# A change to a kernel

A Trainium2 kernel in Tile for eight cores. Each change is traced through the code before it is run; then its result is given, and at the end why.

## The reference

~~~python
import math
import jax, jax.numpy as jnp
from jax import lax
import numpy as np
D_MODEL = 1024
BATCH = 1
SEQ = 1024
DEPTH = 1
DEC_BATCH = 1
DEC_SEQ = 1024
PAST_LEN = 128
MIX_W = D_MODEL
POOL_W = MIX_W // 2
N_POOL = 4
POOL_GROUP = POOL_W // N_POOL
POOL_WINDOWS = (2, 4, 8, 16)
HEAD_DIM = 64
N_HEADS = (MIX_W - POOL_W) // HEAD_DIM
N_KV = 2
GROUP = N_HEADS // N_KV
Q_W = N_HEADS * HEAD_DIM
KV_W = N_KV * HEAD_DIM
IN_W = POOL_W + Q_W + 2 * KV_W
AX_DIM = HEAD_DIM // 2
ROPE_THETA = 10000.0
GRID_W = 64
Q_BLOCK = 128
D_FF = ((8 * D_MODEL // 3 + 255) // 256) * 256
PLE_DIM = 256
EPS = 1e-6
kernel_name = "hybrid_pool_gqa_axial_encoder"
def rms_norm(x, g):
    xf = x.astype(jnp.float32)
    y = xf * lax.rsqrt(jnp.mean(xf * xf, axis=-1, keepdims=True) + EPS)
    return (y * g.astype(jnp.float32)).astype(x.dtype)
def axial_rope_tables(seq):
    rows = seq // GRID_W
    row = jnp.repeat(jnp.arange(rows, dtype=jnp.float32), GRID_W)
    col = jnp.tile(jnp.arange(GRID_W, dtype=jnp.float32), rows)
    inv = 1.0 / (ROPE_THETA ** (jnp.arange(0, AX_DIM, 2, dtype=jnp.float32) / AX_DIM))
    ang = jnp.concatenate([row[:, None] * inv, col[:, None] * inv], axis=-1)
    return jnp.cos(ang), jnp.sin(ang)
def apply_rope(x, cos, sin):
    xf = x.astype(jnp.float32).reshape(*x.shape[:-1], HEAD_DIM // 2, 2)
    x0, x1 = xf[..., 0], xf[..., 1]
    c = cos[None, :, None, :]
    s = sin[None, :, None, :]
    out = jnp.stack([x0 * c - x1 * s, x0 * s + x1 * c], axis=-1)
    return out.reshape(x.shape).astype(x.dtype)
def pool_mixer(u, pool_w, pool_scale):
    B, S, _ = u.shape
    uf = u.astype(jnp.float32).reshape(B, S, N_POOL, POOL_GROUP)
    cs = jnp.concatenate([jnp.zeros((B, 1, N_POOL, POOL_GROUP), jnp.float32),
                          jnp.cumsum(uf, axis=1)], axis=1)
    t = jnp.arange(S)
    outs = []
    for g, w in enumerate(POOL_WINDOWS):
        lo = jnp.clip(t - w // 2, 0, S - 1)
        hi = jnp.clip(t + (w - 1 - w // 2), 0, S - 1)
        win = cs[:, hi + 1, g] - cs[:, lo, g]
        cnt = (hi - lo + 1).astype(jnp.float32)[None, :, None]
        outs.append(win / cnt - uf[:, :, g])
    m = jnp.stack(outs, axis=2).astype(u.dtype)
    y = jnp.einsum('bsgc,gcd->bsgd', m, pool_w)
    return y.reshape(B, S, POOL_W) * pool_scale
def block_attention(q, k, v):
    B, S, _, _ = q.shape
    nblk = S // Q_BLOCK
    scale = 1.0 / math.sqrt(HEAD_DIM)
    qb = q.reshape(B, nblk, Q_BLOCK, N_KV, GROUP, HEAD_DIM).transpose(1, 0, 2, 3, 4, 5)
    def one_block(qblk):
        s = jnp.einsum('bqkgd,bskd->bkgqs', qblk, k, preferred_element_type=jnp.float32) * scale
        p = jax.nn.softmax(s, axis=-1).astype(v.dtype)
        return jnp.einsum('bkgqs,bskd->bqkgd', p, v)
    o = lax.map(one_block, qb)
    return o.transpose(1, 0, 2, 3, 4, 5).reshape(B, S, Q_W)
def encoder_layer(x, p, ln_mix_pre, ln_mix_post, w_in, pool_w, pool_scale, q_norm, k_norm, w_out,
                  ln_ffn_pre, ln_ffn_post, w_gate, w_up, w_down, w_ple_proj, w_ple_gate, b_ple_gate):
    B, S, _ = x.shape
    cos, sin = axial_rope_tables(S)
    h = rms_norm(x, ln_mix_pre)
    z = h @ w_in
    u = z[..., :POOL_W]
    q = z[..., POOL_W:POOL_W + Q_W].reshape(B, S, N_HEADS, HEAD_DIM)
    k = z[..., POOL_W + Q_W:POOL_W + Q_W + KV_W].reshape(B, S, N_KV, HEAD_DIM)
    v = z[..., POOL_W + Q_W + KV_W:].reshape(B, S, N_KV, HEAD_DIM)
    pool_out = pool_mixer(u, pool_w, pool_scale)
    q = apply_rope(rms_norm(q, q_norm), cos, sin)
    k = apply_rope(rms_norm(k, k_norm), cos, sin)
    attn_out = block_attention(q, k, v)
    mix = jnp.concatenate([pool_out, attn_out], axis=-1) @ w_out
    x = x + rms_norm(mix, ln_mix_post)
    h = rms_norm(x, ln_ffn_pre)
    f = (jax.nn.silu(h @ w_gate) * (h @ w_up)) @ w_down
    x = x + rms_norm(f, ln_ffn_post)
    e = p @ w_ple_proj
    g = jax.nn.sigmoid((x @ w_ple_gate + b_ple_gate).astype(jnp.float32)).astype(x.dtype)
    return x + e * g
def setup_float32(seed: int = 0) -> dict:
    key = jax.random.key(0)
    ks = jax.random.split(key, 24)
    f32 = jnp.float32
    def nrm(k, shape, scale):
        return jax.random.normal(k, shape, f32) * scale
    def gain(k, shape):
        return 1.0 + 0.05 * jax.random.normal(k, shape, f32)
    return {
        "x_prompt": nrm(ks[0], (BATCH, SEQ, D_MODEL), 1.0),
        "x_sample": nrm(ks[1], (DEC_BATCH, DEC_SEQ, D_MODEL), 1.0),
        "p_prompt": nrm(ks[2], (DEPTH, BATCH, SEQ, PLE_DIM), 1.0),
        "p_sample": nrm(ks[3], (DEPTH, DEC_BATCH, DEC_SEQ, PLE_DIM), 1.0),
        "ln_mix_pre": gain(ks[4], (DEPTH, D_MODEL)),
        "ln_mix_post": gain(ks[5], (DEPTH, D_MODEL)),
        "w_in": nrm(ks[6], (DEPTH, D_MODEL, IN_W), D_MODEL ** -0.5),
        "pool_w": nrm(ks[7], (DEPTH, N_POOL, POOL_GROUP, POOL_GROUP), POOL_GROUP ** -0.5),
        "pool_scale": gain(ks[8], (DEPTH, POOL_W)),
        "q_norm": gain(ks[9], (DEPTH, HEAD_DIM)),
        "k_norm": gain(ks[10], (DEPTH, HEAD_DIM)),
        "w_out": nrm(ks[11], (DEPTH, MIX_W, D_MODEL), MIX_W ** -0.5),
        "ln_ffn_pre": gain(ks[12], (DEPTH, D_MODEL)),
        "ln_ffn_post": gain(ks[13], (DEPTH, D_MODEL)),
        "w_gate": nrm(ks[14], (DEPTH, D_MODEL, D_FF), D_MODEL ** -0.5),
        "w_up": nrm(ks[15], (DEPTH, D_MODEL, D_FF), D_MODEL ** -0.5),
        "w_down": nrm(ks[16], (DEPTH, D_FF, D_MODEL), D_FF ** -0.5),
        "w_ple_proj": nrm(ks[17], (DEPTH, PLE_DIM, D_MODEL), PLE_DIM ** -0.5),
        "w_ple_gate": nrm(ks[18], (DEPTH, D_MODEL, D_MODEL), D_MODEL ** -0.5),
        "b_ple_gate": nrm(ks[19], (DEPTH, D_MODEL), 0.02),
    }
def reference_float32(x_prompt, x_sample, p_prompt, p_sample, ln_mix_pre, ln_mix_post, w_in, pool_w, pool_scale,
              q_norm, k_norm, w_out, ln_ffn_pre, ln_ffn_post, w_gate, w_up, w_down,
              w_ple_proj, w_ple_gate, b_ple_gate):
    def trunk(x, p):
        for i in range(DEPTH):
            x = encoder_layer(x, p[i], ln_mix_pre[i], ln_mix_post[i], w_in[i], pool_w[i], pool_scale[i],
                              q_norm[i], k_norm[i], w_out[i], ln_ffn_pre[i], ln_ffn_post[i],
                              w_gate[i], w_up[i], w_down[i], w_ple_proj[i], w_ple_gate[i], b_ple_gate[i])
        return x
    y_prompt = trunk(x_prompt, p_prompt)
    y_sample = trunk(x_sample, p_sample)
    return (y_prompt, y_sample)
_drawn_inputs = setup_float32
def setup_float32(seed=0):
    import zlib
    import numpy as np
    out = dict(_drawn_inputs(seed))
    spreads = {}
    factors = {'q_norm': 8.0, 'k_norm': 8.0, 'b_ple_gate': 29.053}
    for name, (base, spread) in spreads.items():
        noise = np.random.default_rng([zlib.crc32(name.encode()), seed]).standard_normal(out[name].shape)
        drawn = base * np.exp(spread * noise) if base else spread * noise
        out[name] = __import__('jax').numpy.asarray(drawn.astype(out[name].dtype))
    for name, factor in factors.items():
        out[name] = (out[name] * factor).astype(out[name].dtype)
    return out
def setup_inputs():
    return {k: jnp.asarray(v).astype(jnp.bfloat16) for k, v in setup_float32(0).items()}
def reference(**inputs):
    out = reference_float32(**{k: v.astype(jnp.float32) for k, v in inputs.items()})
    return jax.tree.map(lambda v: v.astype(jnp.bfloat16), out)
~~~

## The kernel

This version passes the check below. Parts that the changes do not touch are left out, as marked.

~~~python
import contextlib
import types
import numpy as np
import concourse.bass as bass
import concourse.tile as tile
from concourse import mybir
from concourse.libnrt import PhysicalAddress, get_dma_mask_from_physical, logical_to_physical_core_id
from concourse.libnrt import TRN2_NUM_CORES_PER_NODE as NODE
BF = mybir.dt.bfloat16
F16 = mybir.dt.float16
F32 = mybir.dt.float32
ALU = mybir.AluOpType
ACT = mybir.ActivationFunctionType
AX = mybir.AxisListType
_SHARD = ("core_a", "core_b", "hbm")
EPS = 1e-6
WINDOWS = (2, 4, 8, 16)
MSCALE = 256.0
def input_shard_spec():
    return {
        "p_prompt": (None, None, _SHARD, None),
        "p_sample": (None, None, _SHARD, None),
    }
def _tables():
# ... lines 25 to 27 left out
    inv = (1.0 / (np.float32(10000.0) ** (np.arange(0, 32, 2, dtype=np.float32) / np.float32(32)))).astype(np.float32)
    ang = np.concatenate([row[:, None] * inv, col[:, None] * inv], axis=-1).astype(np.float32)
    c, s = np.cos(ang), np.sin(ang)
    rope = np.zeros((1024, 128), np.float32)
# ... lines 32 to 37 left out
    for g, w in enumerate(WINDOWS):
        lo = np.clip(t - w // 2, 0, 1023)
        hi = np.clip(t + (w - 1 - w // 2), 0, 1023)
        cnt[:, g, :] = (1.0 / (hi - lo + 1)).reshape(8, 128)
    mask = np.ones((8, 32), np.float32)
    mask[0, 0:8] = 0
    mask[0, 16:24] = 0
# ... lines 45 to 47 left out
def _route(logical, node_id_4):
    phys = [logical_to_physical_core_id(lg, node_id_4, trn_type="TRN2") for lg in (logical, logical - logical % 8)]
    return phys[1], get_dma_mask_from_physical(*phys)
def routes(arm):
    lg, node = arm.logical % NODE, arm.node_id_4
    first = lg - lg % 8
    total = sum(bin(_route(first + r, node)[1]).count("1") for r in range(1, 8))
    return (*_route(lg, node), total)
SAME_ARMS = [_route(lg, 0) for lg in range(NODE)] == [_route(lg, 1) for lg in range(NODE)]
def kernel(tc, ins, outs):
# ... lines 58 to 63 left out
    id16_d = nc.inline_tensor(np.eye(128, dtype=np.float16), name="ident_tab")
    xs = [ins["x_prompt"], ins["x_sample"]]
    ps = [ins["p_prompt"], ins["p_sample"]]
    w_in, w_out = ins["w_in"][0], ins["w_out"][0]
    w_gate, w_up, w_down = ins["w_gate"][0], ins["w_up"][0], ins["w_down"][0]
    w_pg, w_pp = ins["w_ple_gate"][0], ins["w_ple_proj"][0]
    ET = mybir.EngineType
    with contextlib.ExitStack() as stack, (
        tc.sbuf_pool(name="wr", bufs=8)) as wr, (
        tc.sbuf_pool(name="cst", bufs=1)) as cst, (
        tc.sbuf_pool(name="act", bufs=1)) as act, (
        tc.sbuf_pool(name="tmp", bufs=2)) as tmp, (
        tc.psum_pool(name="ps", bufs=1)) as ps_pool, (
        tc.manual_schedule(engines={ET.PE, ET.SP, ET.Activation, ET.DVE, ET.Pool})):
        ph1 = stack.enter_context(contextlib.ExitStack())
        p1 = ph1.enter_context(tc.sbuf_pool(name="p1", bufs=1))
        def pbank(shape, dt=F32, tag="st", bufs=3):
            return ps_pool.tile(shape, dt, name="ps_" + tag, tag=tag, bufs=bufs)
        phS = stack.enter_context(contextlib.ExitStack())
        psS = phS.enter_context(tc.psum_pool(name="psS", bufs=1))
        def pbig(shape, dt=F32):
            return psS.tile(shape, dt, name="ps_s", tag="s", bufs=2)
        w_in_r = w_in.rearrange("(ko p) n -> p ko n", p=128)
        wkv = wr.tile([128, 4096], BF, name="wr", tag="wr")[:, 0:2048].rearrange("p (a n) -> p a n", n=256)
        nc.scalar.dma_start(out=wkv[:, 0:4, :], in_=w_in_r[:, 0:4, 1024:1280])
        id16 = cst.tile([128, 128], F16, name="id16")
        nc.gpsimd.dma_start(out=id16[:], in_=id16_d[:, :])
        g8 = cst.tile([8, 3, 128], BF, name="g8")
        nc.gpsimd.dma_start(out=g8[:, 0, :], in_=ins["ln_mix_pre"][0].rearrange("(a b) -> a b", a=8))
        pid = nc.partition_id()
        warm = cst.tile([128, 512], BF, name="warm")
        nc.vector.memset(warm[:], 0.0)
        bple = cst.tile([128, 1024], BF, name="bple")
        nc.gpsimd.memset(bple[:], 0.0)
        wps = pbig([128, 2, 512])
        for i in range(8):
            nc.tensor.matmul(wps[:, 0, :], lhsT=warm[:, 0:128], rhs=warm[:], start=True, stop=True)
        nc.scalar.preload_act_table(ACT.Exp)
        x_sb = act.tile([128, 2, 1024], BF, name="x_sb")
        for t in range(2):
            nc.sync.dma_start(out=x_sb[:, t, :], in_=xs[t][0, bass.ds(pid * 128, 128), :])
        nc.sync.dma_start(out=wkv[:, 4:8, :], in_=w_in_r[:, 4:8, 1024:1280])
        qkn = cst.tile([128, 2, 64], BF, name="qkn")
        nc.scalar.dma_start(out=qkn[:, 0, :], in_=ins["k_norm"][0].partition_broadcast(128))
        rope = cst.tile([128, 128], F32, name="rope")
        nc.scalar.dma_start(out=rope[:], in_=rope_d[bass.ds(pid * 128, 128), :])
        xh_sb = tmp.tile([128, 1024], BF, name="xh_sb", tag="h", bufs=2)[0:32, :]
# ... lines 111 to 113 left out
        for t in range(2):
            nc.gpsimd.dma_start(out=xh_sb[t * 16:t * 16 + 8, :], in_=xs[t][0, bass.ds(left, 8), :])
            nc.gpsimd.dma_start(out=xh_sb[t * 16 + 8:t * 16 + 16, :], in_=xs[t][0, bass.ds(right, 8), :])
        hmask = cst.tile([32, 1], F32, name="hmask")
        nc.gpsimd.dma_start(out=hmask[:], in_=mask_d[bass.ds(pid * 32, 32), :])
        def wtile(src, ncols, pool=None, bufs=None):
            pool = pool or wr
            t_ = pool.tile([128, 4096], BF, name="wr", tag="wr")
            v = t_[:, 0:src.shape[1] * ncols].rearrange("p (a n) -> p a n", n=ncols)
            d = nc.sync.dma_start(out=v, in_=src)
            return v, d
        kaug = p1.tile([65, 8, 2, 2, 128], F16, name="kaug")
        icnt = p1.tile([128, 4, 128], F16, name="icnt")
        nc.sync.dma_start(out=qkn[:, 1, :], in_=ins["q_norm"][0].partition_broadcast(128))
        wq = wr.tile([128, 4096], BF, name="wr", tag="wr").rearrange("p (a n) -> p a n", n=512)
        for q in range(4):
            nc.sync.dma_start(out=wq[:, 2 * q:2 * q + 2, :], in_=w_in_r[:, 2 * q:2 * q + 2, 512:1024])
        nc.sync.dma_start(out=kaug[64:65].rearrange("o r g t k -> o (r g t k)"), in_=ones_d[:, :])
        p_sb = p1.tile([128, 2, 256], BF, name="p_sb")
        nc.sync.dma_start(out=g8[:, 1, :], in_=ins["ln_ffn_pre"][0].rearrange("(a b) -> a b", a=8))
        nc.sync.dma_start(out=g8[0:4, 2, :], in_=ins["pool_scale"][0].rearrange("(a b) -> a b", a=4))
        wu, _ = wtile(w_in_r[:, :, 0:512], 512)
        ones = cst.tile([128, 128], F16, name="ones")
        nc.vector.memset(ones[:], 1.0)
        mhalf = cst.tile([128, 8], F32, name="mhalf")
        nc.vector.memset(mhalf[:], -0.5)
        vaug = p1.tile([128, 8, 2, 2, 65], BF, name="vaug")
        mine_v = p1.tile([128, 2, 2, 65], BF, name="mine_v")
        nc.vector.memset(mine_v[:, :, :, 64:65], 1.0)
        negid = cst.tile([128, 128], BF, name="negid")
        nc.vector.tensor_scalar(out=negid[:], in0=id16[:], scalar1=-1.0 / MSCALE, scalar2=None, op0=ALU.mult)
        idb = cst.tile([128, 128], BF, name="idb")
        nc.vector.tensor_copy(idb[:], id16[:])
        def vtile():
            return tmp.tile([128, 16], F32, name="var", tag="var", bufs=4)
        def sstile():
            return tmp.tile([128, 2], F32, name="ss", tag="ss", bufs=6)
        def square(src, acc, parts=128):
            junk = tmp.tile([128, 1024], BF, name="junk", tag="junk", bufs=1)[0:parts, 0:src.free_size()]
            nc.scalar.activation(junk, src, ACT.Square, accum_out=acc)
        def power(v, parts=128, n=1):
            r = tmp.tile([128, 8], F32, name="rstd", tag="rstd", bufs=6)[0:parts, 0:n]
            nc.gpsimd.tensor_tensor(out=r, in0=v, in1=mhalf[0:parts, 0:n], op=ALU.pow)
            return r
        def mean_eps(ss, eps):
            v = vtile()
            nc.vector.tensor_scalar(out=v[:, 0:1], in0=ss[:, 0:1], scalar1=1.0 / 1024, scalar2=eps, op0=ALU.mult, op1=ALU.add)
            nc.vector.scalar_tensor_tensor(out=v[:, 1:2], in0=ss[:, 1:2], scalar=1.0 / 1024, in1=v[:, 0:1], op0=ALU.mult, op1=ALU.add)
            return v[:, 1:2]
        hT = p1.tile([128, 8, 2, 144], F16, name="hT")
        gT = cst.tile([128, 3, 8], F32, name="gT")
        def gain_ps(i, n):
            pg8 = pbank([128, n], BF)
            nc.tensor.transpose(pg8[:], g8[0:n, i, :], idb[0:n, 0:n])
            return pg8
        def x_T(t):
            pt = [pbank([128, 4, 128], BF) for _ in range(2)]
            for k in range(8):
                nc.tensor.transpose(pt[k // 4][:, k % 4, :], x_sb[:, t, k * 128:(k + 1) * 128], idb[:])
            for hf in range(2):
                ks = slice(hf * 4, hf * 4 + 4)
                if hf and not t:
                    for k in range(4, 8):
                        nc.scalar.activation(hT[:, k, t, 8:136], pt[1][:, k - 4, :], ACT.Copy, scale=gT[:, 0, k:k + 1])
                else:
                    nc.vector.tensor_tensor(out=hT[:, ks, t, 8:136], in0=pt[hf][:], in1=gT[:, 0, ks].unsqueeze(2).to_broadcast([128, 4, 128]), op=ALU.mult)
        nc.vector.tensor_copy(gT[:, 0, :], gain_ps(0, 8)[:])
# ... lines 181 to 185 left out
        def table(i, sc):
            C = cst.tile([128, 64], F32, name=f"C{i}")
            S = cst.tile([128, 64], F32, name=f"S{i}")
            gn = qkn[:, i, :]
            nc.vector.scalar_tensor_tensor(out=C[:], in0=gn, scalar=sc, in1=rope[:, 0:64], op0=ALU.mult, op1=ALU.mult)
            gp = gn.rearrange("p (i two) -> p i two", two=2)
            Sv = S[:].rearrange("p (i two) -> p i two", two=2)
            rv = rope[:, 64:128].rearrange("p (i two) -> p i two", two=2)
            for a in range(2):
                nc.vector.scalar_tensor_tensor(out=Sv[:, :, a], in0=gp[:, :, 1 - a], scalar=sc, in1=rv[:, :, a], op0=ALU.mult, op1=ALU.mult)
            return C, S
        tab_k = table(0, 1.0)
        tab_q = table(1, 0.125)
        epsx = cst.tile([128, 2], F32, name="epsx")
        vx = vtile()[:, 0:2]
        nc.vector.tensor_scalar(out=vx, in0=ssx[:], scalar1=1.0 / 1024, scalar2=EPS, op0=ALU.mult, op1=ALU.add)
        nc.vector.tensor_scalar(out=epsx[:], in0=vx, scalar1=EPS, scalar2=None, op0=ALU.mult)
        rx = power(vx, n=2)
        scratch = []
        for _ in range(2):
            a = p1.tile([128, 4, 2, 144], F32, name="a", tag="a", bufs=2)
            flat = a[:].rearrange("p g t e -> p (g t e)")
            scratch += [flat[:, i * 256:(i + 1) * 256] for i in range(4)]
        def rtile(n):
            if n == 256 and scratch:
                return scratch.pop(0)
            return tmp.tile([128, 512], F32, name="t2k", tag="t2k", bufs=5)[:, 0:n]
        def rope_square(src, na, nb):
            n = na * nb
            sq = rtile(n * 64)
            nc.scalar.activation(sq[:, 0:n * 64].rearrange("p (a b d) -> p a b d", a=na, d=64), src, ACT.Square)
            return sq
        def rope_norm(src, sq, nb, tab, eps, out):
            V = nc.vector
            C, S = tab
# ... lines 221 to 223 left out
            ss = tmp.tile([128, 16], F32, name="ssh", tag="ssh", bufs=3)
# ... lines 225 to 227 left out
            def v4(t_):
                return t_.rearrange("p (a b d) -> p a b d", a=2, d=64)
            def h4(ap, a):
                return ap.rearrange("p a b (i two) -> p a b i two", two=2)[:, :, :, :, a]
            def bc(ap, shape):
                return ap.unsqueeze(1).unsqueeze(1).to_broadcast(shape)
            def red():
                V.tensor_reduce(out=ss[:, 0:n], in_=sq[:, 0:n * 64].rearrange("p (h d) -> p h d", d=64), axis=AX.X, op=ALU.add)
            def var():
                V.scalar_tensor_tensor(out=v.rearrange("p (a b) -> p a b", a=2), in0=ss[:, 0:n].rearrange("p (a b) -> p a b", a=2),
                                       scalar=1.0 / 64, in1=eps.unsqueeze(2).to_broadcast([128, 2, nb]), op0=ALU.mult, op1=ALU.add)
            def pw():
                st.y = power(v, n=n)
            def cos():
                V.tensor_tensor(out=v4(t1), in0=src, in1=bc(C[:], sh), op=ALU.mult)
            def sin(a):
                V.tensor_tensor(out=h4(v4(t2), a), in0=h4(src, 1 - a), in1=bc(S2[:, :, a], [128, 2, nb, 32]), op=ALU.mult)
            def add():
                V.tensor_tensor(out=t1, in0=t1, in1=t2, op=ALU.add)
            def fin():
                V.tensor_tensor(out=out, in0=v4(t1), in1=st.y.rearrange("p (a b) -> p a b", a=2).unsqueeze(3).to_broadcast(sh), op=ALU.mult)
            st.red, st.var, st.pw, st.cos, st.sin, st.add, st.fin = red, var, pw, cos, sin, add, fin
            return st
        GB = [list(range(8))]
        mine_k = p1.tile([128, 2, 128], F16, name="mine_k")
        mine_ka = p1.tile([64, 2, 2, 128], F16, name="mine_ka")
        every = p1.tile([128, 8, 2, 128], F16, name="every")
        ccs = contextlib.ExitStack()
        cc = ccs.enter_context(tc.collective(replica_groups=GB, shared_outs=[every[:], kaug[0:64], vaug[:]], sems=3))
# ... lines 257 to 260 left out
        kro = tmp.tile([128, 2, 2, 64], F16, name="kro", tag="kro", bufs=1)
# ... lines 262 to 264 left out
        qT = p1.tile([128, 2, 4, 128], F16, name="qT")
        qaug = p1.tile([65, 2, 2, 2, 2, 128], F16, name="qaug")
        pqs = [None, None]
        def q_half(h, ks):
            for k in ks:
                nc.tensor.matmul(pq0[h][:, 0, 0:256].rearrange("p (g c) -> p g c", g=2), lhsT=hT[:, k, 0, 8:136],
                                 rhs=wq[:, k, :].rearrange("p (g h c) -> p g h c", g=2, h=2)[:, :, h, :], start=(k == 0), stop=(k == 7))
        def q_proj(t, k0, k1):
            if k0 == 0:
                pqs[t] = pbank([128, 512])
            for k in range(k0, k1):
                nc.tensor.matmul(pqs[t][:], lhsT=hT[:, k, t, 8:136], rhs=wq[:, k, :], start=(k == 0), stop=(k == 7))
        def rope_norm_pool(src, sq):
            G = nc.gpsimd
            C, S = tab_q
            S2 = S[:].rearrange("p (i two) -> p i two", two=2)
            qro = tmp.tile([128, 4, 2, 64], F16, name="qro", tag="qro", bufs=2)
            t1 = tmp.tile([128, 512], F32, name="t1", tag="t2k", bufs=5)
            t2 = tmp.tile([128, 512], F32, name="t2", tag="t2k", bufs=5)
            def v3(t_):
                return t_[:].rearrange("p (h d) -> p h d", d=64)
            def h3(t_, a):
                return t_[:].rearrange("p (h i two) -> p h i two", two=2, i=32)[:, :, :, a]
# ... lines 288 to 292 left out
            ss = tmp.tile([128, 16], F32, name="ssh", tag="ssh", bufs=3)
# ... lines 294 to 299 left out
        def q_transpose(t, qro, j0, j1):
            pqt = pbank([128, j1 - j0, 128], F16)
            for j in range(j0, j1):
                nc.tensor.transpose(pqt[:, j - j0, :], qro[:, j, :, :].rearrange("p g d -> p (g d)"), id16[:])
            nc.scalar.copy(qT[:, t, j0:j1, :], pqt[:])
        def q_aug(t, eng):
            for g in range(2):
                eng(qaug[0:64, t, :, g, :, :], qT[g * 64:(g + 1) * 64, t, :, :].rearrange("p (h j) k -> p h j k", h=2))
# ... lines 308 to 313 left out
        qro0 = tmp.tile([128, 4, 2, 64], F16, name="qro", tag="qro", bufs=2)
# ... lines 315 to 342 left out
        def halo_T(ks):
            for k in ks:
                nc.scalar.activation(hT[:, k, :, :].rearrange("p t (s e) -> p t s e", e=8)[:, :, ::17, :], ph[:, k, :].rearrange("p (t s e) -> p t s e", t=2, s=2), ACT.Copy, scale=gT[:, 0, k:k + 1])
        halo_T(range(1))
        q_proj(1, 0, 2)
        pk = pbank([128, 2, 128], F16, tag="o", bufs=1)
        for t in range(2):
            nc.tensor.transpose(pk[:, t, :], kro[:, t, :, :].rearrange("p g d -> p (g d)"), id16[:])
        pka = pbank([128, 2, 2, 128], F16)
        for g in range(2):
            for t in range(2):
                nc.tensor.transpose(pka[0:64, g, t, :], kro[:, t, g, :], id16[:])
        nc.scalar.copy(mine_k[:], pk[:])
        nc.scalar.copy(mine_ka[:], pka[0:64])
        vh = vtile()[0:32, 0:1]
        nc.vector.tensor_scalar(out=vh, in0=ssh, scalar1=1.0 / 1024, scalar2=EPS, op0=ALU.mult, op1=ALU.add)
        ue = p1.tile([128, 4, 288], F32, name="ue")
        rb = p1.tile([128, 2, 144], F32, name="rb")
        inc = cc.remote_dma_broadcast_einops(every[:].rearrange("p r t k -> p r (t k)"), mine_k[:].rearrange("p t k -> p (t k)"), remote_sem=cc.sems[0], repeat="R p f -> S p R f")
        inc = cc.remote_dma_broadcast_einops(kaug[0:64].rearrange("p r g t k -> p r (g t k)"), mine_ka[:].rearrange("p g t k -> p (g t k)"), remote_sem=cc.sems[1], repeat="R p f -> S p R f")
        inc = cc.remote_dma_broadcast_einops(vaug[:].rearrange("p r t g d -> p r (t g d)"), mine_v[:].rearrange("p t g d -> p (t g d)"), remote_sem=cc.sems[2], repeat="R p f -> S p R f")
        trigger = cc.last_trigger
        q_proj(1, 2, 8)
        halo_T(range(1, 8))
# ... lines 367 to 370 left out
        rq[1].sin(1)
        rq[1].add()
        rq[1].fin()
        rh = power(vh, 32)
        rhm = tmp.tile([32, 1], F32, name="rhm", tag="rhm", bufs=1)
        dg = p1.tile([128, 3, 128], F16, name="dg")
        q_transpose(0, qro0, 0, 2)
        qs1 = tmp.tile([128, 512], F32, name="qs1", tag="t2k", bufs=5)
        nc.scalar.copy(qs1[:], pqs[1][:])
        qsq1 = rope_square(pqs[1][:].rearrange("p (a h d) -> p a h d", a=1, d=64), 1, 8)
        for t in range(2):
            nc.scalar.activation(dg[:, t, :], id16[:], ACT.Copy, scale=rx[:, t:t + 1])
        nc.vector.tensor_tensor(out=rhm[:], in0=rh, in1=hmask[:], op=ALU.mult)
        q1_rest = rope_norm_pool(qs1, qsq1)
        q1 = next(q1_rest)
        pT = act.tile([128, 2, 2, 128], BF, name="pT")
        nc.scalar.activation(dg[0:32, 2, 0:32], id16[0:32, 0:32], ACT.Copy, scale=rhm[:])
        def u_proj(g):
            pu = pbank([128, 288])
            for k in range(8):
                nc.tensor.matmul(pu[:], lhsT=wu[:, k, g * 128:(g + 1) * 128], rhs=hT[:, k, :, :].rearrange("p t e -> p (t e)"), start=(k == 0), stop=(k == 7))
                if k == 3:
                    yield
            nc.scalar.copy(ue[:, g, :], pu[:])
            yield
        def u_scale(g):
            nc.gpsimd.tensor_tensor(out=ue[:, g, :], in0=ue[:, g, :], in1=rb[:].rearrange("p t e -> p (t e)"), op=ALU.mult)
        fl0 = u_proj(0)
        next(fl0)
        fl1 = u_proj(1)
        cc.wait_inc(cc.sems[0], inc, acquire=[every[:]])
        cc.wait_inc(cc.sems[1], inc, acquire=[kaug[0:64]])
        cc.wait_inc(cc.sems[2], inc, acquire=[vaug[:]])
        ccs.close()
        poolw = p1.tile([128, 4, 128], BF, name="poolw")
        first = nc.sync.dma_start(out=poolw[:], in_=ins["pool_w"][0].rearrange("g c d -> c g d"))
        tc.add_manual_dep(first.ins, trigger.ins.name, mybir.DependencyInfo(mybir.DependencyClass.Sync, mybir.DependencyReason.DATA), reason="the exchange goes first")
        nc.sync.dma_start(out=icnt[:].rearrange("p a b -> p (a b)"), in_=cnt_d[bass.ds(pid, 1), :].flatten().partition_broadcast(128))
        for t in range(2):
            nc.sync.dma_start(out=p_sb[:, t, :], in_=ps[t][0, 0])
        w_out_r = w_out.rearrange("(ko p) n -> p ko n", p=128)
        wo = [wtile(w_out_r[:, 4 * i:4 * i + 4, :], 1024)[0] for i in range(2)]
        gains = {}
        wpp = act.tile([128, 2, 1024], BF, name="wpp")
        nc.sync.dma_start(out=wpp[:], in_=w_pp.rearrange("(ko p) n -> p ko n", p=128))
        gains["ln_mix_post"] = cst.tile([128, 1024], BF, name="ln_mix_post")
        nc.sync.dma_start(out=gains["ln_mix_post"][:], in_=ins["ln_mix_post"][0].partition_broadcast(128))
        nc.sync.dma_start(out=bple[0:1, :], in_=ins["b_ple_gate"][0:1, :])
        wg_r = w_gate.rearrange("(ko p) n -> p ko n", p=128)
        wu_r = w_up.rearrange("(ko p) n -> p ko n", p=128)
        wgt, wut = [], []
        def load_gu(i, pg=None, pu=None):
            n = min(512, 2816 - 512 * i)
            wgt.append(wtile(wg_r[:, :, 512 * i:512 * i + n], n, pg)[0])
            wut.append(wtile(wu_r[:, :, 512 * i:512 * i + n], n, pu)[0])
        for i in range(3):
            load_gu(i)
        mixT = act.tile([128, 8, 2, 128], BF, name="mixT")
        mT = p1.tile([128, 4, 2, 128], BF, name="mT")
        def mixer():
            uev = ue[:].rearrange("p g (t e) -> p g t e", t=2)
            prev = uev
            for g in range(4):
# ... lines 434 to 436 left out
                a = p1.tile([128, 4, 2, 144], F32, name="a", tag="a", bufs=2)
                src = prev if g == 0 else prev[:, 1:5 - g]
                if g == 0:
                    i0, i1 = src[:, :, :, lo - 1:hi - 1], src[:, :, :, lo:hi]
                else:
                    i0, i1 = src[:, :, :, lo - sh:hi - sh], src[:, :, :, lo + sh:hi + sh]
                for t in range(2):
                    nc.gpsimd.tensor_tensor(out=a[:, 0:4 - g, t, lo:hi], in0=i0[:, :, t], in1=i1[:, :, t], op=ALU.add)
                md = tmp.tile([128, 2, 128], F32, name="md", tag="md", bufs=2)
                nc.gpsimd.tensor_tensor(out=md[:], in0=a[:, 0, :, 8:136], in1=icnt[:, g:g + 1, :].to_broadcast([128, 2, 128]), op=ALU.mult)
                nc.gpsimd.tensor_tensor(out=mT[:, g, :, :], in0=md[:], in1=uev[:, g, :, 8:136], op=ALU.subtract)
                prev = a
                if g == 0:
                    q_aug(1, nc.gpsimd.tensor_copy)
        def pool_out(g):
            py = pbank([128, 2, 128])
            nc.tensor.matmul(py[:], lhsT=poolw[:, g, :], rhs=mT[:, g, :, :], start=True, stop=True)
            nc.vector.tensor_scalar(out=mixT[:, g, :, :], in0=py[:], scalar1=gT[:, 2, g:g + 1], scalar2=None, op0=ALU.mult)
        def p_T():
            ppt = pbank([128, 2, 2, 128], BF)
            for t in range(2):
                for k in range(2):
                    nc.tensor.transpose(ppt[:, t, k, :], p_sb[:, t, k * 128:(k + 1) * 128], idb[:])
            nc.scalar.mul(pT[:], ppt[:], 0.5)
        e_sb = act.tile([128, 1024], BF, name="e_sb")
        def e_proj(t, hf, pe):
            for k in range(2):
                nc.tensor.matmul(pe[:], lhsT=pT[:, t, k, :], rhs=wpp[:, k, hf * 512:(hf + 1) * 512], start=(k == 0), stop=(k == 1))
        def e_first(hf):
            pe = pbank([128, 512])
            e_proj(0, hf, pe)
            nc.scalar.copy(e_sb[:, hf * 512:(hf + 1) * 512], pe[:])
        pmaxs = [tmp.tile([128, 2, 2, 2], F32, name=f"pmax{n}", tag="pmax", bufs=4) for n in range(4)]
        def s_unit(n, j2, c):
            t, h = n // 2, n % 2
            sp = pbig([128, 2, 512])
            for g in range(2):
                nc.tensor.matmul(sp[:, g, :], lhsT=qT[g * 64:(g + 1) * 64, t, 2 * h + j2, :],
                                 rhs=every[g * 64:(g + 1) * 64, 4 * c:4 * c + 4, t, :], start=True, stop=True)
            nc.vector.tensor_reduce(out=pmaxs[n][:, c, :, j2], in_=sp[:], axis=AX.X, op=ALU.max)
        negms = [None] * 4
        def neg_max(n):
            negms[n] = tmp.tile([128, 4], BF, name="negm", tag="negm", bufs=2)
            nc.vector.tensor_tensor(out=negms[n][:].rearrange("p (g j) -> p g j", g=2), in0=pmaxs[n][:, 0], in1=pmaxs[n][:, 1], op=ALU.max)
        def m_row(n):
            t, h = n // 2, n % 2
            pm = pbank([128, 512])
            for i in range(4):
                nc.tensor.matmul(pm[64:65, i * 128:(i + 1) * 128], lhsT=negms[n][:, i:i + 1], rhs=negid[:], start=True, stop=True)
            nc.scalar.copy(qaug[64:65, t, h].rearrange("p g j k -> p (g j k)"), pm[64:65, :])
        attns = [tmp.tile([128, 2, 4, 64], BF, name=f"attn{t}", tag="attn", bufs=2) for t in range(2)]
        LAG = 3
        def attn_steps(n):
            t, h = n // 2, n % 2
            po = pbank([128, 4, 65], tag="o", bufs=1)
            pend = []
            def pv(kb, PT):
                for i in range(4):
                    nc.tensor.matmul(po[:, i, :], lhsT=PT[:, i, :], rhs=vaug[:, kb, t, i // 2, :], start=(kb == 0 and i == 0), stop=(kb == 7 and i == 3), skip_group_check=True)
            for kb in range(8):
# ... lines 497 to 499 left out
                PT = p1.tile([128, 4, 128], BF, name="PT", tag="PT", bufs=6)
# ... lines 501 to 507 left out
            rs = tmp.tile([128, 4], F32, name="rs", tag="rs", bufs=2)
# ... lines 509 to 511 left out
        def attn_T(n):
            t, h = n // 2, n % 2
            pa = pbank([128, 2, 128], BF)
            for g in range(2):
                nc.tensor.transpose(pa[:, g, :], attns[t][:, g, 2 * h:2 * h + 2, :].rearrange("p j d -> p (j d)"), idb[:])
            for g in range(2):
                (nc.scalar.copy if n in (0, 3) else nc.vector.tensor_copy)(mixT[:, 4 + 2 * g + h, t, :], pa[:, g, :])
        def chain():
            for n in range(4):
                yield from attn_steps(n)
        units = [(n, j2, c) for n in range(4) for j2 in range(2) for c in range(2)]
        def fills():
            yield from fl1
            for g in range(2, 4):
                yield from u_proj(g)
            q_transpose(1, q1, 0, 4)
            yield
        def after_first():
            next(fl0)
            q_transpose(0, qro0, 2, 4)
            q_aug(0, nc.scalar.copy)
        def rb_row():
            prb = pbank([128, 288], tag="o", bufs=1)
            for t in range(2):
                nc.tensor.matmul(prb[:, t * 128:(t + 1) * 128], lhsT=ones[:], rhs=dg[:, t, :], start=True, stop=True)
            nc.tensor.matmul(prb[:, 256:288], lhsT=ones[0:32, :], rhs=dg[0:32, 2, 0:32], start=True, stop=True)
            nc.scalar.copy(rb[:, :, 8:136], prb[:, 0:256].rearrange("p (t e) -> p t e", t=2))
            prh = prb[:, 256:288].rearrange("p (t s e) -> p t s e", t=2, s=2)
            for s in range(2):
                nc.scalar.copy(rb[:, :, s * 136:s * 136 + 8], prh[:, :, s, :])
# ... lines 542 to 571 left out
        def pwide(n=2):
            return [psW.tile([128, 512], F32, name="ps_w", tag="w") for _ in range(n)]
        x1 = act.tile([128, 2, 1024], F32, name="x1")
        h2T = act.tile([128, 8, 2, 128], F16, name="h2T")
        KO = ((4, 6, 5, 7, 0, 1, 2, 3), (0, 1, 2, 3, 4, 6, 5, 7))
        def half_stats(src, st, hf, gain, eps):
            square(src[:], st.ss[:, hf:hf + 1])
            if hf:
                st.r = power(mean_eps(st.ss, eps))
            nc.vector.tensor_tensor(out=st.sg[:, hf * 512:hf * 512 + 512], in0=src[:], in1=gain[:, hf * 512:hf * 512 + 512], op=ALU.mult)
        def post_norm(st, base, out):
            for hf in range(2):
                sl = slice(hf * 512, hf * 512 + 512)
                nc.vector.scalar_tensor_tensor(out=out[:, sl], in0=st.sg[:, sl], scalar=st.r, in1=base[:, sl], op0=ALU.mult, op1=ALU.add)
        def stats(n=2):
            return types.SimpleNamespace(ss=sstile(), sg=tmp.tile([128, 1024], F32, name="sgn", tag="n", bufs=1), pm=pwide(n))
# ... lines 588 to 603 left out
        def mid_norm(t):
# ... lines 605 to 612 left out
            hs[t] = tmp.tile([128, 1024], F16, name="h", tag="h", bufs=2)
# ... lines 614 to 617 left out
        def h2_T(t):
            pt = [pbank([128, 4, 128], F16) for _ in range(2)]
            for k in range(8):
                nc.tensor.transpose(pt[k // 4][:, k % 4, :], hs[t][:, k * 128:(k + 1) * 128], id16[:])
            nc.vector.tensor_tensor(out=h2T[:, 0:4, t, :], in0=pt[0][:], in1=gT[:, 1, 0:4].unsqueeze(2).to_broadcast([128, 4, 128]), op=ALU.mult)
            for k in range(4, 8):
                nc.scalar.activation(h2T[:, k, t, :], pt[1][:, k - 4, :], ACT.Copy, scale=gT[:, 1, k:k + 1])
        aT = act.tile([128, 22, 2, 128], BF, name="aT")
        def ffn(b, t0, nt):
            pg = psW.tile([128, 2, 256], F32, name="ps_w", tag="w") if b % 2 else pbank([128, 2, 256])
            i, o = b // 4, (b % 4) * 128
            n = nt * 128
            for a, w in enumerate((wgt, wut)):
                for k in range(8):
                    nc.tensor.matmul(pg[:, a, 0:n], lhsT=w[i][:, k, o:o + 128], rhs=h2T[:, k, t0:t0 + nt, :].rearrange("p t e -> p (t e)"), start=(k == 0), stop=(k == 7))
            th = tmp.tile([128, 256], F32, name="th", tag="th", bufs=3)
            nc.scalar.activation(th[:, 0:n], pg[:, 0, 0:n], ACT.Tanh, scale=0.5)
            sg = tmp.tile([128, 256], F32, name="sg", tag="sg", bufs=3)
            nc.vector.scalar_tensor_tensor(out=sg[:, 0:n], in0=th[:, 0:n], scalar=1.0, in1=pg[:, 0, 0:n], op0=ALU.add, op1=ALU.mult)
            nc.vector.tensor_tensor(out=aT[:, b, t0:t0 + nt, :].rearrange("p t e -> p (t e)"), in0=pg[:, 1, 0:n], in1=sg[:, 0:n], op=ALU.mult)
        def steps(it, n):
            for _ in range(n):
                next(it, None)
# ... lines 641 to 651 left out
        for i in range(3):
            next(at)
            steps(w1, 1)
        next(at)
        p_T()
        next(m0)
        steps(w1, 3)
        for _ in at:
            pass
        next(m0)
        steps(w1, 3)
        attn_T(3)
        next(m0)
        next(m0)
        steps(w1, 3)
        e_first(0)
# ... lines 668 to 670 left out
        for b in range(early):
# ... lines 672 to 674 left out
            if b < 4:
                next(m1)
            if b == 5:
                e_first(1)
# ... lines 679 to 690 left out
        gains["ln_ffn_post"] = p2.tile([128, 1024], BF, name="ln_ffn_post")
        nc.sync.dma_start(out=gains["ln_ffn_post"][:], in_=ins["ln_ffn_post"][0].partition_broadcast(128))
        wpg_r = w_pg.rearrange("(ko p) n -> p ko n", p=128)
        wpg = [wtile(wpg_r[:, 4 * i:4 * i + 4, :], 1024)[0] for i in range(2)]
        for b in range(b0):
            ffn(b, 1, 1)
        for b in range(b0, 22):
            ffn(b, 0, 2)
        x2 = p2.tile([128, 2, 1024], F32, name="x2")
        x2T = p2.tile([128, 8, 2, 128], BF, name="x2T")
        gath = [wgt[3], wut[3], wgt[4], wut[4]]
        xbs = [None, None]
        def down_half(t, hf, pd, at=None, then=None):
            for k in range(22):
                if k == at:
                    then()
                nc.tensor.matmul(pd[hf][:], lhsT=aT[:, k, t, :], rhs=wd[k // 4][:, k % 4, hf * 512:(hf + 1) * 512], start=(k == 0), stop=(k == 21))
        def down_rows(t, st):
            xbs[t] = tmp.tile([128, 1024], BF, name="xb", tag="h", bufs=2)
            for a, b in ((0, 512), (512, 1024)):
                nc.vector.scalar_tensor_tensor(out=xbs[t][:, a:b], in0=st.sg[:, a:b], scalar=st.r, in1=x1[:, t, a:b], op0=ALU.mult, op1=ALU.add)
        def x2_T(t, pt, evac):
            for hf in range(2):
                for k in range(4 * hf, 4 * hf + 4):
                    nc.tensor.transpose(pt[hf][:, k % 4, :], xbs[t][:, k * 128:(k + 1) * 128], idb[:])
                evac[hf](x2T[:, hf * 4:hf * 4 + 4, t, :], pt[hf][:])
                yield
        def x2_rows(t, st, a, n, eng=nc.vector):
            sl = slice(a, a + n)
            if eng is nc.vector:
                eng.scalar_tensor_tensor(out=x2[:, t, sl], in0=st.sg[:, sl], scalar=st.r, in1=x1[:, t, sl], op0=ALU.mult, op1=ALU.add)
            else:
                eng.tensor_scalar(out=x2[:, t, sl], in0=st.sg[:, sl], scalar1=st.r, scalar2=None, op0=ALU.mult)
                eng.tensor_tensor(out=x2[:, t, sl], in0=x2[:, t, sl], in1=x1[:, t, sl], op=ALU.add)
        def t_banks():
            return [pbank([128, 4, 128], BF) for _ in range(2)]
        pieces = [(0, 0, 512), (0, 512, 256), (0, 768, 256)] + [(1, 256 * i, 256) for i in range(4)]
        gv = [gath[t * 2 + c // 512][:, :, c % 512:c % 512 + n] for t, c, n in pieces]
        def ple_bias(i, tag="st", bufs=3):
            t, c, n = pieces[i]
            pgt = pbank([128, 512], tag=tag, bufs=bufs)[:, 0:n]
            nc.tensor.matmul(pgt, lhsT=ones[:], rhs=bple[:, c:c + n], start=True, stop=False, skip_group_check=True)
            return pgt
        def ple_mm(i, pgt):
            t, c, n = pieces[i]
            for k in range(8):
                nc.tensor.matmul(pgt, lhsT=x2T[:, k, t, :], rhs=wpg[k // 4][:, k % 4, c:c + n], start=False, stop=(k == 7), skip_group_check=True)
            return pgt
        ys = [None] * len(pieces)
        def ple_gate(i, pgt, eng=nc.vector):
            t, c, n = pieces[i]
            sl = slice(c, c + n)
            sg = tmp.tile([128, 512], F32, name="sgm", tag="t2k", bufs=5)[:, 0:n]
            nc.scalar.activation(sg, pgt, ACT.Tanh, scale=0.5)
            yield
            m = tmp.tile([128, 512], F32, name="eg", tag="t2k", bufs=5)[:, 0:n]
            e = e1[c // 512][:, c % 512:c % 512 + n] if t else e_sb[:, sl]
            if eng is nc.gpsimd:
                eng.tensor_tensor(out=m, in0=sg, in1=e, op=ALU.mult)
            else:
                eng.scalar_tensor_tensor(out=m, in0=sg, scalar=1.0, in1=e, op0=ALU.add, op1=ALU.mult)
            yield
            ys[i] = tmp.tile([128, n], BF, name="y", tag=f"y{n}", bufs=6 if n == 256 else 1)[:]
            eng.tensor_tensor(out=ys[i], in0=m, in1=x2[:, t, sl], op=ALU.add)
        NP = len(pieces)
        AFTER = {0: (0,), 2: (1,), 3: (2,), 4: (3,), 6: (4, 5, 6)}
        def own(i):
            t, c, n = pieces[i]
            nc.scalar.dma_start(out=outs[t][0, 0:128, c:c + n], in_=ys[i])
        def send(cc, i):
            for arm in tc.SwitchCoreId([ET.Pool, ET.SP], n=NODE if SAME_ARMS else 2 * NODE):
                dst, mine, total = routes(arm)
                pa = PhysicalAddress.from_phys(dst)
                r = arm.logical % 8
                if r:
                    cc.remote_dma(gv[i][:, r, :], ys[i], remote_sem=cc.sems[i], local_sem=cc.sems[NP], pid=pa.pnc, routing_id=pa.rid, dma_engine_mask=mine)
                    if i == NP - 1:
                        cc.wait_inc(cc.sems[NP], NP * bin(mine).count("1"), acquire_for_writing=ys, block_collective=True)
                else:
                    if i == 0:
                        cc.wait_entry_barrier(synchronizes=[gt[:] for gt in gath])
                    for j in AFTER.get(i, ()):
                        t, c, n = pieces[j]
                        cc.wait_inc(cc.sems[j], total, acquire=[gv[j][:, 1:8, :]])
                        nc.sync.dma_start(out=outs[t][0, 128:1024, c:c + n].rearrange("(r p) f -> p r f", p=128), in_=gv[j][:, 1:8, :])
        def half(t, hf, st, at=None, then=None):
            down_half(t, hf, st.pm, at, then)
            half_stats(st.pm[hf], st, hf, gains["ln_ffn_post"], 4 * EPS)
        def last_quarters(st):
            t, v = 1, vtile()
            ss = sstile()
            for q in range(2):
                sl = slice(512 + 256 * q, 768 + 256 * q)
                pq = psW.tile([128, 512], F32, name="ps_w", tag="w")[:, 0:256]
                for k in range(22):
                    nc.tensor.matmul(pq, lhsT=aT[:, k, t, :], rhs=wd[k // 4][:, k % 4, sl], start=(k == 0), stop=(k == 21))
                square(pq, ss[:, q:q + 1])
                if q == 0:
                    nc.vector.tensor_scalar(out=v[:, 0:1], in0=st.ss[:, 0:1], scalar1=1.0 / 1024, scalar2=4 * EPS, op0=ALU.mult, op1=ALU.add)
                nc.vector.scalar_tensor_tensor(out=v[:, q + 1:q + 2], in0=ss[:, q:q + 1], scalar=1.0 / 1024, in1=v[:, q:q + 1], op0=ALU.mult, op1=ALU.add)
                if q:
                    st.r = power(v[:, 2:3])
                nc.vector.tensor_tensor(out=st.sg[:, sl], in0=pq, in1=gains["ln_ffn_post"][:, sl], op=ALU.mult)
        st = stats()
        half(0, 0, st)
        half(0, 1, st)
        down_rows(0, st)
        for a in (0, 512):
            x2_rows(0, st, a, 512)
        with tc.collective(replica_groups=GB, shared_outs=[gt[:] for gt in gath], sems=NP + 1) as cc:
            st = stats(1)
            pt = t_banks()
            p0 = ple_bias(0)
            copies = (nc.scalar.copy, nc.vector.tensor_copy)
            half(1, 0, st, 17, lambda: list(x2_T(0, pt, copies)))
            for _ in ple_gate(0, ple_mm(0, p0)):
                pass
            send(cc, 0)
            own(0)
            nc.gpsimd.tensor_tensor(out=x2[:, 0, 512:1024], in0=x2[:, 0, 512:1024], in1=e_sb[:, 512:1024], op=ALU.add)
            last_quarters(st)
            g1 = ple_gate(1, ple_mm(1, ple_bias(1)), nc.gpsimd)
            next(g1)
            g2 = ple_gate(2, ple_mm(2, ple_bias(2)), nc.gpsimd)
            next(g2)
            e1 = pwide()
            down_rows(1, st)
            x2_rows(1, st, 0, 256)
            pt = t_banks()
            xT = x2_T(1, pt, copies)
            next(xT)
            e_proj(1, 0, e1[0])
            next(xT)
            pn = ple_bias(3, "o", 1)
            for q in range(1, 4):
                x2_rows(1, st, 256 * q, 256)
            for i, g in ((1, g1), (2, g2)):
                for _ in g:
                    pass
                send(cc, i)
            for i in range(3, NP):
                ple_mm(i, pn)
                if i == 3:
                    e_proj(1, 1, e1[1])
                g = ple_gate(i, pn)
                next(g)
                if i == 3:
                    own(1)
                    own(2)
                else:
                    own(i - 1)
                pn = ple_bias(i + 1) if i + 1 < NP else None
                for _ in g:
                    pass
                send(cc, i)
            own(NP - 1)
        stack.close()
~~~

## The check

Each version is built for the chip and then run in the instruction-level simulator with its race detector on. The run must end, and the outputs must be finite and agree with the reference within bounds. A version can fail by a data race, a semaphore race, a deadlock, NaN or inf, wrong values, a read of memory that it has not written, or a refusal by the build. The simulator fills memory that was never written with NaN and refuses most reads of bytes that still belong to an earlier tile. Tile gives a tile its slot at its first write; tiles of one tag take their slots in the order in which the code first writes them, while other ready work may be reordered; a deadlock over slots is found when the kernel is built.

## Change 1, to the kernel above

~~~diff
--- before.py
+++ after.py
@@ -94,7 +94,6 @@
         warm = cst.tile([128, 512], BF, name="warm")
         nc.vector.memset(warm[:], 0.0)
         bple = cst.tile([128, 1024], BF, name="bple")
-        nc.gpsimd.memset(bple[:], 0.0)
         wps = pbig([128, 2, 512])
         for i in range(8):
             nc.tensor.matmul(wps[:, 0, :], lhsT=warm[:, 0:128], rhs=warm[:], start=True, stop=True)
@@ -135,6 +134,8 @@
         wu, _ = wtile(w_in_r[:, :, 0:512], 512)
         ones = cst.tile([128, 128], F16, name="ones")
         nc.vector.memset(ones[:], 1.0)
+        mean = cst.tile([128, 128], F16, name="mean")
+        nc.vector.memset(mean[:], 1.0 / 128)
         mhalf = cst.tile([128, 8], F32, name="mhalf")
         nc.vector.memset(mhalf[:], -0.5)
         vaug = p1.tile([128, 8, 2, 2, 65], BF, name="vaug")
@@ -415,7 +416,7 @@
         nc.sync.dma_start(out=wpp[:], in_=w_pp.rearrange("(ko p) n -> p ko n", p=128))
         gains["ln_mix_post"] = cst.tile([128, 1024], BF, name="ln_mix_post")
         nc.sync.dma_start(out=gains["ln_mix_post"][:], in_=ins["ln_mix_post"][0].partition_broadcast(128))
-        nc.sync.dma_start(out=bple[0:1, :], in_=ins["b_ple_gate"][0:1, :])
+        nc.sync.dma_start(out=bple[:], in_=ins["b_ple_gate"][0].partition_broadcast(128))
         wg_r = w_gate.rearrange("(ko p) n -> p ko n", p=128)
         wu_r = w_up.rearrange("(ko p) n -> p ko n", p=128)
         wgt, wut = [], []
@@ -726,32 +727,38 @@
             return [pbank([128, 4, 128], BF) for _ in range(2)]
         pieces = [(0, 0, 512), (0, 512, 256), (0, 768, 256)] + [(1, 256 * i, 256) for i in range(4)]
         gv = [gath[t * 2 + c // 512][:, :, c % 512:c % 512 + n] for t, c, n in pieces]
-        def ple_bias(i, tag="st", bufs=3):
-            t, c, n = pieces[i]
+        def ple_bias(i, tag="st", bufs=3, o=0, n=None):
+            t, c, w = pieces[i]
+            n = n or w
             pgt = pbank([128, 512], tag=tag, bufs=bufs)[:, 0:n]
-            nc.tensor.matmul(pgt, lhsT=ones[:], rhs=bple[:, c:c + n], start=True, stop=False, skip_group_check=True)
+            nc.tensor.matmul(pgt, lhsT=mean[:], rhs=bple[:, c + o:c + o + n], start=True, stop=False, skip_group_check=True)
             return pgt
-        def ple_mm(i, pgt):
-            t, c, n = pieces[i]
+        def ple_mm(i, pgt, o=0, biased=True):
+            t, c, _ = pieces[i]
+            n = pgt.free_size()
             for k in range(8):
-                nc.tensor.matmul(pgt, lhsT=x2T[:, k, t, :], rhs=wpg[k // 4][:, k % 4, c:c + n], start=False, stop=(k == 7), skip_group_check=True)
+                nc.tensor.matmul(pgt, lhsT=x2T[:, k, t, :], rhs=wpg[k // 4][:, k % 4, c + o:c + o + n], start=(not biased and k == 0), stop=(k == 7), skip_group_check=True)
             return pgt
         ys = [None] * len(pieces)
-        def ple_gate(i, pgt, eng=nc.vector):
-            t, c, n = pieces[i]
-            sl = slice(c, c + n)
+        def ple_gate(i, pgt, eng=nc.vector, o=0, biased=True):
+            t, c, w = pieces[i]
+            n = pgt.free_size()
+            sl = slice(c + o, c + o + n)
             sg = tmp.tile([128, 512], F32, name="sgm", tag="t2k", bufs=5)[:, 0:n]
-            nc.scalar.activation(sg, pgt, ACT.Tanh, scale=0.5)
+            if not biased:
+                nc.vector.tensor_tensor(out=sg, in0=pgt, in1=bple[:, sl], op=ALU.add)
+            nc.scalar.activation(sg, pgt if biased else sg, ACT.Tanh, scale=0.5)
             yield
             m = tmp.tile([128, 512], F32, name="eg", tag="t2k", bufs=5)[:, 0:n]
-            e = e1[c // 512][:, c % 512:c % 512 + n] if t else e_sb[:, sl]
+            e = e1[sl.start // 512][:, sl.start % 512:sl.start % 512 + n] if t else e_sb[:, sl]
             if eng is nc.gpsimd:
                 eng.tensor_tensor(out=m, in0=sg, in1=e, op=ALU.mult)
             else:
                 eng.scalar_tensor_tensor(out=m, in0=sg, scalar=1.0, in1=e, op0=ALU.add, op1=ALU.mult)
             yield
-            ys[i] = tmp.tile([128, n], BF, name="y", tag=f"y{n}", bufs=6 if n == 256 else 1)[:]
-            eng.tensor_tensor(out=ys[i], in0=m, in1=x2[:, t, sl], op=ALU.add)
+            if o == 0:
+                ys[i] = tmp.tile([128, w], BF, name="y", tag=f"y{w}", bufs=6 if w == 256 else 1)[:]
+            eng.tensor_tensor(out=ys[i][:, o:o + n], in0=m, in1=x2[:, t, sl], op=ALU.add)
         NP = len(pieces)
         AFTER = {0: (0,), 2: (1,), 3: (2,), 4: (3,), 6: (4, 5, 6)}
         def own(i):
@@ -800,10 +807,10 @@
         with tc.collective(replica_groups=GB, shared_outs=[gt[:] for gt in gath], sems=NP + 1) as cc:
             st = stats(1)
             pt = t_banks()
-            p0 = ple_bias(0)
+            p0 = pbank([128, 512])[:]
             copies = (nc.scalar.copy, nc.vector.tensor_copy)
             half(1, 0, st, 17, lambda: list(x2_T(0, pt, copies)))
-            for _ in ple_gate(0, ple_mm(0, p0)):
+            for _ in ple_gate(0, ple_mm(0, p0, biased=False), biased=False):
                 pass
             send(cc, 0)
             own(0)
@@ -828,7 +835,7 @@
                 for _ in g:
                     pass
                 send(cc, i)
-            for i in range(3, NP):
+            for i in range(3, NP - 1):
                 ple_mm(i, pn)
                 if i == 3:
                     e_proj(1, 1, e1[1])
@@ -839,9 +846,19 @@
                     own(2)
                 else:
                     own(i - 1)
-                pn = ple_bias(i + 1) if i + 1 < NP else None
+                pn = ple_bias(i + 1, n=256 if i + 1 < NP - 1 else 128)
                 for _ in g:
                     pass
                 send(cc, i)
+            i = NP - 1
+            g = ple_gate(i, ple_mm(i, pn))
+            next(g)
+            own(i - 1)
+            pn = ple_mm(i, ple_bias(i, o=128, n=128), o=128)
+            for _ in g:
+                pass
+            for _ in ple_gate(i, pn, o=128):
+                pass
+            send(cc, i)
             own(NP - 1)
         stack.close()
~~~

### Trace

1. The hunks in order.
 - Hunk 1 drops the Pool memset of `bple` (cst, [128,1024] BF).
 - Hunk 2 adds `mean` (cst, [128,128] F16), filled with 1/128 by DVE.
 - Hunk 3 fills all 128 rows of `bple` by a broadcast DMA on SP.
 - Hunk 4 gives `ple_bias`, `ple_mm` and `ple_gate` a column offset `o`, a width and a `biased` switch. It touches PSUM tags "st" and "o", and tmp tags "t2k", "y512" and "y256".
 - Hunk 5 makes `p0` a bare "st" bank with no bias matmul.
 - Hunks 6 and 7 end the loop at piece 5 and run piece 6 as two halves of 128 columns.

2. Does every read of `bple` find written bytes now that `nc.gpsimd.memset(bple[:], 0.0)` is gone? The new DMA is `out=bple[:], in_=ins["b_ple_gate"][0].partition_broadcast(128)`. `b_ple_gate` is [1,1024], so [0] is 1024 long and the destination is [128,1024]. `ln_mix_post` is loaded with the same shapes. All rows and columns are written under that name. The only readers are `ple_bias` and the new DVE add, both later in program order, so Tile puts a wait on the DMA. The memset's write-after-write wait on row 0 goes with it, and nothing else used it. No unwritten row remains.

3. Is the bias still right? The old form summed one live row and 127 zero rows with weight 1. The new one sums 128 copies with weight 1/128. 1/128 is a normal fp16 power of two, the products only change exponent, and accumulation is fp32, so the sum is b. Had `ones` stayed, the result would be 128b, but the line reads `lhsT=mean[:]`. `mean` is memset in full by DVE before any use. Its dtype is that of `ones`, so the F16 by BF operand pairing is not new. `ones` is still read by `rb_row`.

4. Space: `mean` adds 256 bytes per partition. The printed tiles sum as follows.
 - wr is 65,536, cst without `mean` is 8,844, act is 38,912.
 - tmp is 38,244 and p1 is 56,264.
 - The total is 207,800, and 208,056 with `mean`.

 About 208 KiB is the limit, which leaves about 4,800 in that phase. The printed names cover nearly all of the large tiles. After p1 closes, p2 and the extra weight tiles sit in partly omitted lines. wr, cst, act and tmp come to 151,792, leaving about 61,000, and printed p2 takes 2,048 + 8,192 + 4,096 = 14,336. The exact later total cannot be formed. No tag gains buffers.

5. Piece 0: `p0 = pbank([128, 512])[:]` has no first write until `ple_mm(0, p0, biased=False)`. Could the "st" tag (3 slots) lock up? `pt` is created earlier and first written inside `half(1, 0, st, 17, ...)` at k=17. `p0` is written after that half. The order is therefore pt0, pt1, p0, which are three tiles in three slots. The two evacuations are issued inside the same lambda, ahead of the `p0` matmuls.
 Continuing: the bias of 1 takes pt0's slot, and the bias of 2 takes pt1's. The second `t_banks()` takes p0's slot, read by the DVE add already issued, and piece 1's slot, read by the Tanh that `next(g1)` issued. Every release is already issued before the next taker. No cycle forms.

6. Accumulation in `p0`: `start=(not biased and k == 0)` is True at k=0 and False for k=1..7, with stop at 7. For a group alone in its bank, as here, the Trainium skill's PSUM page has the first matmul carry the flag that clears the written bits. It does, over all 512 columns. For biased pieces `not biased` is False, so the bias matmul's `start=True` remains the only clear. No second group shares the bank, since each `pbank` is its own bank.

7. The unbiased gate: `nc.vector.tensor_tensor(out=sg, in0=pgt, in1=bple[:, sl], op=ALU.add)` has one PSUM input and one SBUF input, both [128,512], with an fp32 SBUF output. The skill's PSUM page allows one PSUM tensor input on VectorE. `sg` is then read and rewritten in place by the ScalarE Tanh. Both accesses carry the tile, so DVE, ACT, DVE are ordered by Tile. The value is tanh(0.5(x+b)), as before. `pgt.free_size()` is 512 here, because `p0` is an access pattern from `[:]`. For the sliced banks it is 256 or 128, and `square` already calls the same method on such slices.

8. Loop by hand, NP=7, `range(3, 6)`.
 - i=3: `pn` is the "o" bank of 256 columns. own(1) and own(2) follow, the next bias is piece 4 with n=256 (4<6), then send(3).
 - i=4: own(3), bias of piece 5 with n=256 (5<6), send(4).
 - i=5: own(4), bias of piece 6 with n=128 (6<6 is false), send(5).

 Then i=6: `ple_mm(6, pn)` covers weights 768:896, own(5) follows, and the second bias covers 896:1024. At its end come send(6) and own(6). Every piece is sent and owned once. The semaphore count `NP` in the local wait still matches seven sends, and AFTER[6] is still reached.

9. Last piece, columns: for o=0, `sl` is 768:896 and `e` is `e1[1][:, 256:384]`. For o=128, `sl` is 896:1024 and `e` is `e1[1][:, 384:512]`. `e1[1]` is written by `e_proj(1, 1, e1[1])` at i=3. `x2` for t=1 was written to column 1024 by the q loop. `ys[6]` is allocated only at o=0 with width w=256, and the halves write 0:128 and 128:256. Could `send` read half a tile? `send(cc, i)` is written after both generators are exhausted, and reads `ys[6]` whole, so it waits on both DVE writes. Tag y256 serves pieces 1 to 6, which is six tiles in six slots.

10. Slots in the tail: "st" takes pieces 4, 5, 6a and 6b in rotation. The 6b bias needs piece 4's bank, whose Tanh was issued two pieces earlier. "t2k" has five slots, and its late order is sg, m for piece 5, then sg 6a, m 6a, sg 6b, m 6b. `next(g)` issues the Tanh of 6a, then PE works on 6b, then DVE finishes 6a. All releases precede takers, so there is no wait in a circle. PE writes bank 6b while ACT reads bank 6a, and these are different banks.

11. Pieces 1 and 2 on Pool: with `eng=nc.gpsimd` the product is sg times `e_sb`, all in SBUF, and the "+1" comes from the earlier add into `x2[:, 0, 512:1024]`. Piece 0 keeps the DVE form with +1. The change alters none of this, and no Pool instruction receives a PSUM operand.

12. Weighing: no fault was found. The riskiest new access is the delayed first write of `p0` and its read by the DVE add. It is closed by `start=(not biased and k == 0)` and by the order pt0, pt1, p0 in three slots. The residue is the second-phase space, with 256 bytes of growth. The forecast is a pass.

Verdict before the run: it passes the check (chance of passing: 90 in 100).

### Result

The version passed the check.

## Why change 1 passed

A near version gave wrong values:

~~~text
AssertionError: relative error 4.784431e-02 > 2e-2
assert 0.047844314861643596 < 0.02
~~~

From that version to this one (the hunks that bear on the fault; 4 others are left out):

~~~diff
--- before.py
+++ after.py
@@ -135,4 +135,6 @@
         ones = cst.tile([128, 128], F16, name="ones")
         nc.vector.memset(ones[:], 1.0)
+        mean = cst.tile([128, 128], F16, name="mean")
+        nc.vector.memset(mean[:], 1.0 / 128)
         mhalf = cst.tile([128, 8], F32, name="mhalf")
         nc.vector.memset(mhalf[:], -0.5)
@@ -726,23 +728,28 @@
         pieces = [(0, 0, 512), (0, 512, 256), (0, 768, 256)] + [(1, 256 * i, 256) for i in range(4)]
         gv = [gath[t * 2 + c // 512][:, :, c % 512:c % 512 + n] for t, c, n in pieces]
-        def ple_bias(i, tag="st", bufs=3):
-            t, c, n = pieces[i]
+        def ple_bias(i, tag="st", bufs=3, o=0, n=None):
+            t, c, w = pieces[i]
+            n = n or w
             pgt = pbank([128, 512], tag=tag, bufs=bufs)[:, 0:n]
-            nc.scalar.copy(pgt, bple[:, c:c + n])
+            nc.tensor.matmul(pgt, lhsT=mean[:], rhs=bple[:, c + o:c + o + n], start=True, stop=False, skip_group_check=True)
             return pgt
-        def ple_mm(i, pgt):
-            t, c, n = pieces[i]
+        def ple_mm(i, pgt, o=0, biased=True):
+            t, c, _ = pieces[i]
+            n = pgt.free_size()
             for k in range(8):
-                nc.tensor.matmul(pgt, lhsT=x2T[:, k, t, :], rhs=wpg[k // 4][:, k % 4, c:c + n], start=False, stop=(k == 7), skip_group_check=True)
+                nc.tensor.matmul(pgt, lhsT=x2T[:, k, t, :], rhs=wpg[k // 4][:, k % 4, c + o:c + o + n], start=(not biased and k == 0), stop=(k == 7), skip_group_check=True)
             return pgt
         ys = [None] * len(pieces)
-        def ple_gate(i, pgt, eng=nc.vector):
-            t, c, n = pieces[i]
-            sl = slice(c, c + n)
+        def ple_gate(i, pgt, eng=nc.vector, o=0, biased=True):
+            t, c, w = pieces[i]
+            n = pgt.free_size()
+            sl = slice(c + o, c + o + n)
             sg = tmp.tile([128, 512], F32, name="sgm", tag="t2k", bufs=5)[:, 0:n]
-            nc.scalar.activation(sg, pgt, ACT.Tanh, scale=0.5)
+            if not biased:
+                nc.vector.tensor_tensor(out=sg, in0=pgt, in1=bple[:, sl], op=ALU.add)
+            nc.scalar.activation(sg, pgt if biased else sg, ACT.Tanh, scale=0.5)
             yield
             m = tmp.tile([128, 512], F32, name="eg", tag="t2k", bufs=5)[:, 0:n]
-            e = e1[c // 512][:, c % 512:c % 512 + n] if t else e_sb[:, sl]
+            e = e1[sl.start // 512][:, sl.start % 512:sl.start % 512 + n] if t else e_sb[:, sl]
             if eng is nc.gpsimd:
                 eng.tensor_tensor(out=m, in0=sg, in1=e, op=ALU.mult)
@@ -800,18 +808,16 @@
             st = stats(1)
             pt = t_banks()
-            p0 = ple_bias(0)
+            p0 = pbank([128, 512])[:]
             copies = (nc.scalar.copy, nc.vector.tensor_copy)
             half(1, 0, st, 17, lambda: list(x2_T(0, pt, copies)))
-            for _ in ple_gate(0, ple_mm(0, p0)):
+            for _ in ple_gate(0, ple_mm(0, p0, biased=False), biased=False):
                 pass
             send(cc, 0)
             own(0)
-            p1_, p2_ = ple_bias(1), ple_bias(2)
-            pn = ple_bias(3, "o", 1)
             nc.gpsimd.tensor_tensor(out=x2[:, 0, 512:1024], in0=x2[:, 0, 512:1024], in1=e_sb[:, 512:1024], op=ALU.add)
             last_quarters(st)
-            g1 = ple_gate(1, ple_mm(1, p1_), nc.gpsimd)
+            g1 = ple_gate(1, ple_mm(1, ple_bias(1)), nc.gpsimd)
             next(g1)
-            g2 = ple_gate(2, ple_mm(2, p2_), nc.gpsimd)
+            g2 = ple_gate(2, ple_mm(2, ple_bias(2)), nc.gpsimd)
             next(g2)
             e1 = pwide()
~~~

The delicate place is how the gate bias reaches a PSUM bank that matmuls then add to. For biased pieces `ple_bias` runs `nc.tensor.matmul(pgt, lhsT=mean[:], rhs=bple[:, c + o:c + o + n], start=True, stop=False, ...)`. This clears the bank's written bits, writes 128 × b/128 = b, and sets the bits on the columns used. The eight matmuls with `start=False` therefore add to it. Piece 0 has no seed: `start=(not biased and k == 0)` opens its group, and DVE adds `bple` after the sum.

The near version seeded with `nc.scalar.copy(pgt, bple[:, c:c + n])` and then ran all eight matmuls with `start=False`. The rule is the Trainium skill's PSUM page: ScalarE writes neither set nor clear the bits, and a matmul without the clearing flag overwrites where the bit is clear. There the first weight matmul replaces the bias, and the gate is finite but wrong. That fits `relative error 4.784431e-02 > 2e-2`, with `b_ple_gate` scaled by 29.053. The message names no piece. By the same page two kinds of bank are open to it: one last used by bf16 transposes, which clear the bits and, in its tests, did not set them, and one last used by `ffn`, whose `a = 1` group clears the whole bank's bits after the `a = 0` columns were written. The new matmul seed does not depend on that history.

The trace in hindsight. The forecast was right. Step 6 decided it: it follows `start` through k=0 to 7 for piece 0 and names the bias matmul's `start=True` as the clear for the other pieces. Step 3 closes the value, 128 × 1/128. The trace did not consider a seed written by another engine, which is what the near version's run shows. The sums of step 4 recount to 207,800 and 208,056 bytes, and the loop of step 8 to seven sends. The pass settles the open space doubt of step 4, whose later phase rested on left-out lines, and the slot orders of steps 5 and 10 for the build and the simulator.

To carry over. When a change alters how a PSUM accumulation gets its first value, check that the first matmul issued in its bank × quadrant carries the clearing flag (other groups open in that bank × quadrant then start without it), or that on trn2 the region was memset to 0; on trn2 a nonzero seed written by ScalarE or VectorE survives only where the written bits are set.
